# A change to a kernel

A Trainium2 kernel in raw Bass for eight cores. Each change is traced through the code before it is run; then its result is given, and at the end why.

## The inputs

From the reference program:

~~~python
D_MODEL = 2048
BATCH = 2
SEQ = 8192
DEPTH = 1
MIX_WIDTH = D_MODEL
HEAD_DIM = 128
POOL_WINDOWS = (2, 4, 8, 16)
N_POOL_GROUPS = len(POOL_WINDOWS)
POOL_WIDTH = MIX_WIDTH // 4
POOL_GROUP_DIM = POOL_WIDTH // N_POOL_GROUPS
ATTN_WIDTH = MIX_WIDTH - POOL_WIDTH
N_ATTN_HEADS = ATTN_WIDTH // HEAD_DIM
DILATION_PAIRS = ((128, 1), (512, 4), (2048, 16))
N_DIL_GROUPS = len(DILATION_PAIRS)
HEADS_PER_GROUP = N_ATTN_HEADS // N_DIL_GROUPS
BLOCK = 128
D_FF = ((8 * D_MODEL // 3 + 255) // 256) * 256
D_PLE = 256
NUM_BUCKETS = 32
MAX_EXACT = NUM_BUCKETS // 2
MAX_DISTANCE = 2048
EPS = 1e-6
NEG_INF = -1e30
IN_PROJ_WIDTH = POOL_WIDTH + 3 * ATTN_WIDTH
kernel_name = "hymba_pool_dilated_attn_swiglu_ple"
def setup_inputs(seed: int = 0) -> dict:
    key = jax.random.key(seed)
    ks = jax.random.split(key, 16)
    f32 = jnp.float32
    nrm = lambda k, shape, fan_in: jax.random.normal(k, shape, f32) * (fan_in ** -0.5)
    gain = lambda k, shape: 1.0 + 0.05 * jax.random.normal(k, shape, f32)
    return {
        "x": jax.random.normal(ks[0], (BATCH, SEQ, D_MODEL), f32),
        "p": jax.random.normal(ks[1], (DEPTH, BATCH, SEQ, D_PLE), f32),
        "rel_bias": 0.5 * jax.random.normal(ks[2], (NUM_BUCKETS, N_ATTN_HEADS), f32),
        "norm_mix_g": gain(ks[3], (DEPTH, D_MODEL)),
        "w_in": nrm(ks[4], (DEPTH, D_MODEL, IN_PROJ_WIDTH), D_MODEL),
        "pool_w": nrm(ks[5], (DEPTH, N_POOL_GROUPS, POOL_GROUP_DIM, POOL_GROUP_DIM), POOL_GROUP_DIM),
        "pool_scale": gain(ks[6], (DEPTH, POOL_WIDTH)),
        "w_out": nrm(ks[7], (DEPTH, MIX_WIDTH, D_MODEL), MIX_WIDTH),
        "norm_ffn_g": gain(ks[8], (DEPTH, D_MODEL)),
        "w_gate": nrm(ks[9], (DEPTH, D_MODEL, D_FF), D_MODEL),
        "w_up": nrm(ks[10], (DEPTH, D_MODEL, D_FF), D_MODEL),
        "w_down": nrm(ks[11], (DEPTH, D_FF, D_MODEL), D_FF),
        "norm_ple_g": gain(ks[12], (DEPTH, D_MODEL)),
        "w_ple_gate": nrm(ks[13], (DEPTH, D_MODEL, D_MODEL), D_MODEL),
        "w_ple_proj": nrm(ks[14], (DEPTH, D_PLE, D_MODEL), D_PLE),
        "final_norm_g": gain(ks[15], (D_MODEL,)),
    }
~~~

## The kernel

This version passes the check below. Parts that the changes do not touch are left out, as marked.

~~~python
import numpy as np
from contextlib import ExitStack
import concourse.bass as bass
import concourse.mybir as mybir
from concourse.bass_utils import run_bass_kernel_spmd
F32 = mybir.dt.float32
BF16 = mybir.dt.bfloat16
AF = mybir.ActivationFunctionType
ALU = mybir.AluOpType
NT = 2048
D = 2048
KC = 16
DFF = 5632
TT = 1024
EPS = 1e-6
QSCALE = float(128 ** -0.5)
NEG = -1e30
GD = (1, 4, 16)
NB = TT // 128
PARTS = ((0, 12), (12, 12), (24, 12), (36, 8))
G_FFN, G_PLE, G_FIN, G_MIX = range(4)
REGION = (1, 2, 3, 1, 0, 1, 2, 3)
RING3 = (0, 2, 3, 1)
def gate_order():
    units = [(2 * ap + e, b) for ap in range(2) for b in range(NB) for e in range(2)]
    order = []
    for n in range(len(units) + 2):
        if n < len(units):
            order.append(("pg",) + units[n])
        if n >= 2:
            order.append(("pp",) + units[n - 2])
    return order
GATES = gate_order()
class Signal:
    def __init__(self, nc, stack, name, counts):
        self.sem = stack.enter_context(nc.semaphore(name))
        self.value = 0
        self.at = counts.setdefault(name, {})
        self.counted = "end" in self.at
    def tick(self, event, by=1):
        self.value += by
        self.at[event] = self.value
        self.at["end"] = self.value
        return by
    def when(self, event="end"):
        return self.at[event] if self.counted else 1
def stream_order():
    order = [("T", 0), ("T", 1), ("V", 2, 0), ("T", 2), ("V", 2, 1), ("T", 3), ("V", 2, 2), ("V", 2, 3)]
    for j in range(4):
        order += [("K", 2, j, 0), ("T", 4 + j)]
    for c in range(1, 8):
        groups = [("K", 2, j, c) for j in range(4)]
        if c < 4:
            groups += [("V", 2, 4 * c + k) for k in range(4)]
        step = len(groups) // 4
        for n, key in enumerate(groups):
            order.append(key)
            if n % step == step - 1 and c < 7:
                order.append(("T", 4 * (c + 1) + n // step))
    order += [("V", 2, b) for b in range(16, 32)]
    return order
def head_groups(g, j):
    return [("K", g, j, c) for c in (4, 0, 1, 2, 3)] + [("Q", g, j, c) for c in range(4)]
def attention_order(g, fill, extra):
    order = []
    for k in range(36):
        order += [s for s in extra.get(k, ()) if s[0] in ("ST", "FB")]
        if 0 <= k - 2 < 32:
            order.append(("X", g, (k - 2) // 8, (k - 2) % 8))
        if 0 <= k - 4 < 32:
            order.append(("PV", g, (k - 4) // 8, (k - 4) % 8))
        if k < 32:
            order.append(("S", g, k // 8, k % 8))
        order += [s for s in extra.get(k, ()) if s[0] not in ("ST", "FB")]
        order += fill.get(k, ())
    return order
def spread(steps, slots):
    fill = {}
    for s, k in zip(steps, slots):
        fill.setdefault(k, []).append(s)
    return fill
def in_halves(steps):
    return [("H", s, part) for s in steps for part in range(2)]
def full_order():
    order = stream_order()
    order += [("Q", 2, 0, c) for c in range(4)]
    fill, extra = {}, {}
    for j in range(3):
        fill.update(spread(in_halves([("Q", 2, j + 1, c) for c in range(4)]), [8 * j + n for n in (0, 0, 1, 2, 3, 4, 5, 6)]))
    fill.update(spread(in_halves(head_groups(1, 0)), [24 + n for n in (0, 0, 1, 1, 2, 3, 3, 4, 4, 5, 6, 7, 7, 8, 9, 9, 10, 11)]))
    for j in range(4):
        extra[8 * j + 10] = [("ST", 2, j)]
    order += attention_order(2, fill, extra)
    order += [("V", 1, b) for b in range(20)]
    fill, extra = {}, {}
    for j in range(3):
        fill.update(spread(head_groups(1, j + 1), [8 * j + n for n in (0, 0, 1, 1, 2, 3, 4, 5, 6)]))
    fill.update(spread(head_groups(0, 0), (24, 25, 26, 27, 28, 31, 32, 33, 34)))
    for j in range(4):
        extra[8 * j + 10] = [("ST", 1, j)]
    order += attention_order(1, fill, extra)
    order += [("V", 0, b) for b in range(17)]
    fill, extra = {}, {}
    for j in range(3):
        fill.update(spread(head_groups(0, j + 1), [8 * j + n for n in (0, 0, 1, 1, 2, 3, 4, 5, 6)]))
    for j in range(4):
        extra.setdefault(8 * j + 10, []).append(("ST", 0, j))
        extra.setdefault(8 * j + 12, []).append(("FAC", j))
        for q in range(4):
            extra.setdefault(8 * j + 14 + q, []).append(("FB", j, q))
    pool = {
        24: [("UH",), ("U", 3, 0)], 25: [("U", 3, 1)], 26: [("U", 3, 2)], 27: [("U", 3, 3)],
        28: [("U", 2, 0), ("POST", 3, 0)], 29: [("POST", 3, 1), ("MIX", 3, 0)],
        30: [("U", 2, 1), ("POST", 3, 2), ("MIX", 3, 1)], 31: [("POST", 3, 3), ("MIX", 3, 2)],
        32: [("U", 2, 2), ("MIX", 3, 3)], 33: [("U", 2, 3)],
        34: [("U", 1, 0), ("POST", 2, 0)], 35: [("U", 1, 1), ("POST", 2, 1), ("MIX", 2, 0)],
        36: [("U", 1, 2), ("POST", 2, 2), ("MIX", 2, 1)], 37: [("U", 1, 3), ("POST", 2, 3), ("MIX", 2, 2)],
        38: [("U", 0, 0), ("MIX", 2, 3), ("POST", 1, 0)], 39: [("U", 0, 1), ("POST", 1, 1), ("MIX", 1, 0)],
        40: [("U", 0, 2), ("POST", 1, 2), ("MIX", 1, 1)], 41: [("U", 0, 3), ("POST", 1, 3), ("MIX", 1, 2)],
        42: [("MIX", 1, 3), ("POST", 0, 0), ("POST", 0, 1), ("MIX", 0, 0), ("POST", 0, 2), ("MIX", 0, 1),
             ("POST", 0, 3), ("MIX", 0, 2), ("MIX", 0, 3)],
    }
    for k in range(24, 36):
        fill.setdefault(k, []).extend(pool[k])
    order += attention_order(0, fill, extra)
    for k in range(36, 43):
        order += extra.get(k, [])
        order += pool[k]
    return order
def blocks_of(p):
    return 2 * p, 2 * p + 1
def key_tile(g, blk):
    return 2 * blk if g == 2 else blk // 4 * 5 + blk % 4 if g == 1 else blk
def value_tiles(g, blk):
    if g == 2:
        return blk, 16 + blk
    return key_tile(g, blk), key_tile(g, blk) + 1
def value_place(g, b):
    if g == 2:
        return b, b < 16, b % 16
    if g == 1:
        return (5 * b, True, b) if b < 4 else ((b - 4) // 4 * 5 + 1 + (b - 4) % 4, False, b - 4)
    return b, b == 0, b - 1
def build(counts):
    nc = bass.Bass("TRN2", target_bir_lowering=False)
    def din(name, shape):
        return nc.dram_tensor(name, shape, F32, kind="ExternalInput").ap()
    xh = din("xh", [2 * NT, D])
    pT_d = din("pT_in", [2, 128, NT])
    w_in = din("w_in", [D, 5120])
# ... lines 151 to 163 left out
    out_d = nc.dram_tensor("out", [NT, D], F32, kind="ExternalOutput").ap()
    num_d = nc.dram_tensor("num_d", [2, 4, 128, NT], F32, kind="Internal").ap()
    stat_d = nc.dram_tensor("stat_d", [3, 4, 2, 16, 128], F32, kind="Internal").ap()
    f_d = nc.dram_tensor("f_d", [4, 9, NT], BF16, kind="Internal").ap()
    mix_d = nc.dram_tensor("mix_d", [KC, 128, NT], BF16, kind="Internal").ap()
    x_halo = xh[0:NT, :].rearrange("(i r) f -> i r f", r=16)
    x_own = xh[NT:2 * NT, :].rearrange("(i r) f -> i r f", r=16)
    out_own = out_d.rearrange("(i r) f -> i r f", r=16)
    def wview(w, r0, nk, c0, ncols):
        return w[r0:r0 + nk * 128, c0:c0 + ncols].rearrange("(k p) n -> p k n", p=128)
    with ExitStack() as st:
        def sb(stack, name, shape, dt):
            return stack.enter_context(nc.sbuf_tensor(name, shape, dt))
        def signal(name):
            return Signal(nc, st, name, counts)
# ... lines 179 to 183 left out
        bank = [st.enter_context(nc.psum_tensor(f"bank{i}", [128, 512], F32)) for i in range(8)]
        wr = [None] * 4
        wr[0] = sb(st, "wr0", [128, 8192], BF16)
# ... lines 187 to 191 left out
        wr[1] = sb(st, "wr1", [128, 8192], BF16)
        with ExitStack() as sx:
            k2 = [sb(sx, f"k2_{j}", [128, 16, 2, 128], BF16) for j in range(2)]
        wr[2] = sb(st, "wr2", [128, 8192], BF16)
# ... lines 196 to 200 left out
        wr[3] = sb(st, "wr3", [128, 8192], BF16)
# ... lines 202 to 204 left out
        V = [None] * 3
# ... lines 206 to 212 left out
        with ExitStack() as sx:
            V[1] = sb(sx, "V1", [128, 20, 512], BF16)
            kb[1] = kb[3] = sb(sx, "kb1", [128, 20 * 128], BF16)
        num0 = [None] * 2
        with ExitStack() as sx:
            V[0] = sb(sx, "V0", [128, 17, 512], BF16)
# ... lines 219 to 221 left out
            low = sb(sx, "low", [128, 128], F32)
        hnT = sb(st, "hnT", [128, KC, TT], BF16)
        with ExitStack() as s2:
            with ExitStack() as sx:
# ... lines 226 to 229 left out
                t16 = sb(sx, "t16", [128, 16], F32)
            xnH = sb(s2, "xnH", [128, KC, 512], BF16)
            with ExitStack() as sx:
                x[0:2] = [sb(sx, f"x{i}", [128, D], F32) for i in range(2)]
# ... lines 234 to 237 left out
                rsx = sb(sx, "rsx", [128, 32], F32)
            mo = [None] * 2
            with ExitStack() as sx:
                mo[0] = sb(sx, "mo0", [128, NT], BF16)
# ... lines 242 to 246 left out
            P = [sb(s2, f"P{i}", [128, 512], BF16) for i in range(2)]
            PT = [sb(s2, f"PT{i}", [128, 512], BF16) for i in range(2)]
            with ExitStack() as sx:
                numq = [sb(sx, f"numq{i}", [128, 512], F32) for i in range(4)]
            num0[1] = sb(s2, "num1", [128, NT], F32)
            stat = [sb(s2, f"stat{i}", [128, 32], F32) for i in range(2)]
            stT = sb(s2, "stT", [32, 128], F32)
            uh = sb(s2, "uh", [128, 4, 16], F32)
        act = sb(st, "act", [128, 12 * TT], BF16)
        gbc = sb(st, "gbc", [128, D], F32)
        sg = [sb(st, f"sg{i}", [128, 512], F32) for i in range(3)]
        hb = [sb(st, f"hb{i}", [128, D], BF16) for i in range(2)]
        ss = sb(st, "ss", [128, 3, NB], F32)
        va = sb(st, "va", [128, 3, NB], F32)
        rs = sb(st, "rs", [128, 3, NB], F32)
        actv = act[:, :].rearrange("p (k n) -> p k n", k=12)
        pT = act[:, 8 * TT:10 * TT].rearrange("p (k n) -> p k n", k=2)
        wpp = [act[:, c0:c0 + D].rearrange("p (k n) -> p k n", k=2) for c0 in (10 * TT, 0)]
        const_sp = signal("const_sp")
        const_pool = signal("const_pool")
        const_dve = signal("const_dve")
        w_ld = [signal(f"w_ld{i}") for i in range(4)]
        x_in = [signal(f"x_in{i}") for i in range(4)]
        gmix_in = signal("gmix_in")
        mean_x = signal("mean_x")
        root_x = signal("root_x")
        hx_dve = signal("hx_dve")
        xT_act = signal("xT_act")
        xT_dve = signal("xT_dve")
        tail_pool = signal("tail_pool")
        fill = signal("fill")
        copy_act = signal("copy_act")
        copy_dve = signal("copy_dve")
        bm_in = [signal(f"bm_in{i}") for i in range(2)]
        bias_dve = signal("bias_dve")
        exp_act = signal("exp_act")
        pt_dve = signal("pt_dve")
        num_act = signal("num_act")
        num_out = [signal(f"num_out{i}") for i in range(4)]
        stat_out = signal("stat_out")
        fac_in = signal("fac_in")
# ... lines 288 to 302 left out
        wpp_in = signal("wpp_in")
        mix_in = [signal(f"mix_in{p}") for p in range(NB // 2)]
        h0_in = [signal(f"h0_in{a}") for a in range(4)]
        h_in = [signal(f"h_in{b}") for b in range(NB)]
        g_in = signal("g_in")
        p_in = signal("p_in")
        fill3 = signal("fill3")
        h_dve = signal("h_dve")
        mean_act = signal("mean_act")
        root_pool = signal("root_pool")
        gated_dve = signal("gated_dve")
        hb_dve = signal("hb_dve")
        hn_act = signal("hn_act")
        gate_act = signal("gate_act")
        prod_dve = signal("prod_dve")
        y_dve = signal("y_dve")
        o_out = [signal(f"o_out{i}") for i in range(2)]
        order = full_order()
        steps = [s[1] if s[0] == "H" else s for s in order if s[0] != "H" or s[2] == 1]
        pair_no = {s[1:]: n for n, s in enumerate(s for s in order if s[0] == "S")}
        head_no = {(g, j): (2 - g) * 4 + j for g in range(3) for j in range(4)}
        pool_no = {c: n for n, c in enumerate((3, 2, 1, 0))}
        last_pv = ("PV", 0, 3, 7)
        slot_of = {("K", 2): 0, ("V", 2): 1, ("Q", 2): 0, ("K", 1): 1, ("Q", 1): 2, ("V", 1): 0, ("K", 0): 3,
                   ("Q", 0): 0, ("V", 0): 1, ("U",): 2}
        def slab_of(s):
            return ("U",) if s[0] in ("U", "UH") else s[:2]
        def copier(s):
            if s[0] in ("Q", "U", "UH", "MIX"):
                return copy_act
            if s[0] == "ST":
                return copy_dve
            return copy_act if s[-1] % 2 == 0 else copy_dve
        last_copy = {}
        for s in steps:
            if s[0] in ("K", "Q", "V"):
                last_copy[(copier(s),) + (s[:2] if s[0] == "V" else s[:3])] = s
        def out_order(tt):
            if tt == 0:
                first = [(a, b) for a in range(2) for b in range(NB)]
            else:
                first = [(a, b) for b in range(NB) for a in range(2)]
            return first + [(a, b) for b in range(NB) for a in (2, 3)]
        slabs, groups3 = [], []
        for tt in range(NT // TT):
            slabs += [("out", tt, a) for a in range(4)]
            groups3 += [("out", tt, a, b) for a, b in out_order(tt)]
            for q, (f0, nf) in enumerate(PARTS):
                for fl in range(f0, f0 + nf):
                    if fl % 4 == 0:
# ... lines 353 to 358 left out
            groups3 += [(kind, tt, a, b) for kind, a, b in GATES]
        slab_no = {key: n for n, key in enumerate(slabs)}
        slab_last = {}
        for key in groups3:
# ... lines 363 to 368 left out
        units = [key for key in groups3 if key[0] in ("g", "pg")]
        unit_no = {key: n for n, key in enumerate(units)}
        def freed3(key):
            if key[0] in ("out", "dn"):
                return h_dve, key
            if key[0] in ("g", "pg"):
                return gate_act, key
            return (prod_dve, key) if key[0] == "u" else (gated_dve, key)
        def unit_end(unit):
            return (prod_dve, ("u",) + unit[1:]) if unit[0] == "g" else (h_dve, unit)
        place, before, reader = {}, {}, {}
        def put(key, n, sig, event):
            place[key] = n
            before[key] = reader.get(n)
            reader[n] = (sig, event)
# ... lines 384 to 408 left out
        for n, key in enumerate(groups3):
            put(key, n % 6, *freed3(key))
        def bank3(key):
            return bank[place[key]]
        def query_place(g, j, c):
            buf = qb[head_no[g, j] % 2][:, :]
            if g == 2:
                return buf.rearrange("p (r i) -> p r i", r=16)[:, :, 32 * c:32 * c + 32]
            if g == 1:
                return buf.rearrange("p (r b a i) -> p r b a i", r=4, b=4, a=4)[:, :, c, :, :]
            return buf.rearrange("p (b r i) -> p b r i", b=16, r=16)[:, 4 * c:4 * c + 4, :, :]
        def query_source(g, src):
            if g == 2:
                return src.rearrange("p (i r) -> p r i", r=16)
            if g == 1:
                return src.rearrange("p (i a r) -> p r a i", a=4, r=4)
            return src.rearrange("p (b i r) -> p b r i", b=4, r=16)
        def keys_of(g, j):
            return k2[j][:, :, :, :].rearrange("p r h i -> p (r h i)") if g == 2 else kb[head_no[g, j] - 4]
        def key_place(g, j, c):
            if g == 2:
                if c < 4:
                    return k2[j][:, 4 * c:4 * c + 4, 0, :]
                return k2[j][:, :, 1, 32 * (c - 4):32 * (c - 4) + 32]
            buf = kb[head_no[g, j] - 4]
            at = 0 if c == 4 else 1 + c
            if g == 1:
                return buf[:, :].rearrange("p (r b i) -> p r b i", r=4, b=5)[:, :, at, :]
            return buf[:, 0:128] if c == 4 else buf[:, 128 + 512 * c:640 + 512 * c]
        def key_source(g, c, src):
            if g == 2:
                return src.rearrange("p (r i) -> p r i", r=4) if c < 4 else src.rearrange("p (i r) -> p r i", r=16)
            if g == 1:
                return src.rearrange("p (i r) -> p r i", r=4)
            return src[:, 0:128] if c == 4 else src
        def sums_place(g, j, t):
            if g == 2:
                return numq[t % 4][:, :]
            if g == 1:
                return numq[t % 4][:, :].rearrange("p (a b i) -> p a b i", a=4, b=4)
            return num0[j % 2][:, :].rearrange("p (r b i) -> p r b i", r=16, i=8)[:, :, 4 * t:4 * t + 4, :]
        def sums_source(g, src):
            if g == 2:
                return src
            if g == 1:
                return src.rearrange("p (b a i) -> p a b i", a=4, b=4)
            return src.rearrange("p (b r i) -> p r b i", b=4, r=16)
        def tensor_program():
            pe = nc.tensor
            pe.wait_ge(const_pool.sem, const_pool.when("i"))
            seen = set()
            def group(key):
                if before[key]:
                    sig, event = before[key]
                    pe.wait_ge(sig.sem, sig.when(event))
                return bank[place[key]]
            def slab(s):
                key = slab_of(s)
                if key not in seen:
                    pe.wait_ge(w_ld[slot_of[key]].sem, w_ld[slot_of[key]].when(key))
                    seen.add(key)
                return wr[slot_of[key]][:, :].rearrange("p (k n) -> p k n", k=KC)
            def copied(kind, g, j=None):
                key = (kind, g) if j is None else (kind, g, j)
                for sig in (copy_act, copy_dve):
                    if (sig,) + key in last_copy:
                        pe.wait_ge(sig.sem, sig.when(last_copy[(sig,) + key]))
            def turned_x(n):
                pe.wait_ge(xT_act.sem, xT_act.when(n))
                pe.wait_ge(xT_dve.sem, xT_dve.when(n))
            for s in order:
                ks, opened = range(KC), None
                if s[0] == "H":
                    ks, opened, s = range(8 * s[2], 8 * s[2] + 8), s[2] == 1, s[1]
                if s[0] == "T":
                    n = s[1]
                    pe.wait_ge(hx_dve.sem, hx_dve.when(n))
                    for half in range(2):
                        bv = group(("T", n, half))[:, :].bitcast(BF16)
                        for k in range(8):
                            c = (8 * half + k) * 128
                            t = pe.transpose(bv[:, k * 128:(k + 1) * 128], hx[:, c:c + 128], identb[:])
                        t.then_inc(fill.sem, fill.tick(("T", n, half)))
                elif s[0] in ("K", "Q"):
                    kind, g, j, c = s
                    wv = slab(s)[:, :, j * 128:(j + 1) * 128]
                    if g == 2 and kind == "K":
                        turned_x(4 * c + 3)
                        src = xnT[:, :, REGION[c] * 512:(REGION[c] + 1) * 512]
                    elif c < 4:
                        src = xnT[:, :, c * 512:(c + 1) * 512]
                    else:
                        if s == ("K", 1, 0, 4):
                            pe.wait_ge(tail_pool.sem, tail_pool.when(15))
                        src = xnH[:, :, :] if g == 1 else xnH[:, :, 384:512]
                    bk = bank[place[s]] if opened else group(s)
                    bo = bk[:, 0:128] if g == 0 and c == 4 else bk[:, :]
                    for kc in ks:
                        t = pe.matmul(bo, wv[:, kc, :], src[:, kc], start=(kc == 0), stop=(kc == KC - 1))
                    if opened is not False:
                        t.then_inc(fill.sem, fill.tick(s))
                elif s[0] == "V":
                    _, g, b = s
                    wv = slab(s)
                    at, halo, n = value_place(g, b)
                    if g == 2:
                        turned_x(b)
                        c0 = REGION[b // 4] * 512 + b % 4 * 128
                        src = xnT[:, :, c0:c0 + 128] if halo else xnT[:, :, n:NT:16]
                    elif g == 1:
                        r, c0 = (n, 0) if halo else (n // 4, n % 4 * 512)
                        src = (xnH if halo else xnT)[:, :, c0 + r:c0 + 512:4]
                    else:
                        src = xnH[:, :, 384:512] if halo else xnT[:, :, n * 128:(n + 1) * 128]
                    bk = group(s)
                    for kc in range(KC):
                        t = pe.matmul(bk[:, :], src[:, kc], wv[:, kc, :], start=(kc == 0), stop=(kc == KC - 1))
                    t.then_inc(fill.sem, fill.tick(s))
                elif s[0] == "S":
                    _, g, j, p = s
                    if p == 0:
                        copied("Q", g, j)
                        copied("K", g, j)
                    bk = group(s)
                    keys = keys_of(g, j)
                    queries = qb[head_no[g, j] % 2]
                    for e, blk in enumerate(blocks_of(p)):
                        k0 = key_tile(g, blk) * 128
                        t = pe.matmul(bk[:, e * 256:(e + 1) * 256], queries[:, blk * 128:(blk + 1) * 128],
                                      keys[:, k0:k0 + 256], start=True, stop=True)
                    t.then_inc(fill.sem, fill.tick(s))
                elif s[0] == "X":
                    n = pair_no[s[1:]]
                    pe.wait_ge(exp_act.sem, exp_act.when(n))
                    bv = group(s)[:, :].bitcast(BF16)
                    for q in range(4):
                        t = pe.transpose(bv[:, q * 128:(q + 1) * 128], P[n % 2][:, q * 128:(q + 1) * 128], identb[:])
                    t.then_inc(fill.sem, fill.tick(s))
                elif s[0] == "PV":
# ... lines 548 to 551 left out
                    pe.wait_ge(pt_dve.sem, pt_dve.when(n))
                    sums = group(s) if p % 2 == 0 else bank[7]
                    for e, blk in enumerate(blocks_of(p)):
                        co = (p % 2 * 2 + e) * 128
                        for hh, tile in enumerate(value_tiles(g, blk)):
                            t = pe.matmul(sums[:, co:co + 128], V[g][:, tile, j * 128:(j + 1) * 128],
                                          PT[n % 2][:, e * 256 + hh * 128:e * 256 + (hh + 1) * 128],
                                          start=(hh == 0), stop=(hh == 1))
                    t.then_inc(fill.sem, fill.tick(s))
                elif s[0] == "ST":
# ... lines 562 to 564 left out
                    pe.wait_ge(exp_act.sem, exp_act.when(pair_no[g, j, 7]))
                    bk = group(s)
                    pe.transpose(bk[0:32, 0:128], stat[head_no[g, j] % 2][:, :], identf[:]
                                 ).then_inc(fill.sem, fill.tick(s))
                elif s[0] == "FB":
# ... lines 570 to 573 left out
                    for g in range(3):
                        bk = group(s + (g,))
                        pe.matmul(bk[:, :], sel[:, g, :], frow[q % 2][:, :], start=True, stop=True
                                  ).then_inc(fill.sem, fill.tick(s + (g,)))
                elif s[0] == "UH":
                    wv = slab(s)
                    bk = group(s)
                    for c in range(4):
                        for kc in range(KC):
                            t = pe.matmul(bk[:, c * 16:(c + 1) * 16], wv[:, kc, c * 128:(c + 1) * 128],
                                          xnH[:, kc, 496:512], start=(kc == 0), stop=(kc == KC - 1))
                    t.then_inc(fill.sem, fill.tick(s))
                elif s[0] == "U":
# ... lines 587 to 600 left out
            def slab3(key):
                n = slab_no[key]
                landed = w_ld[RING3[n % 4]]
                pe.wait_ge(landed.sem, landed.when(key))
                return wr[RING3[n % 4]]
            def by_token(key, src, b, wv, nk):
                bk = group(key)
                for kk in range(nk):
                    t = pe.matmul(bk[:, :], src[:, kk, :], wv[:, kk, :], start=(kk == 0), stop=(kk == nk - 1))
                t.then_inc(fill3.sem, fill3.tick(key))
            turned = [(pt_dve, "end"), (num_act, "end")]
            def turn(kind, tt, b):
                pe.wait_ge(hb_dve.sem, hb_dve.when((kind, tt, b)))
                for half in range(2):
                    for sig, event in turned[-2:]:
                        pe.wait_ge(sig.sem, sig.when(event))
                    bv = bank[6 + half][:, :].bitcast(BF16)
                    for k in range(8):
                        c = (8 * half + k) * 128
                        t = pe.transpose(bv[:, k * 128:(k + 1) * 128], hb[b % 2][:, c:c + 128], identb[:])
                    t.then_inc(fill3.sem, fill3.tick((kind, tt, b, half)))
                turned.append((hn_act, (kind, tt, b, 1)))
# ... lines 623 to 674 left out
        def scalar_program():
            sc = nc.scalar
            def mean_of_x(n):
                c = n // 4
                if c in (3, 5, 6, 7):
                    old = {3: 0, 5: 3, 6: 1, 7: 2}[c]
                    sc.wait_ge(fill.sem, fill.when(("V", 2, 4 * old + 3)))
                    sc.wait_ge(tail_pool.sem, tail_pool.when(4 * old + 3))
                sc.wait_ge(x_in[n % 4].sem, x_in[n % 4].when(n))
                c0 = REGION[c] * 512 + n % 4 * 128
                sc.activation(xnT[:, :, c0:c0 + 128], x[n % 4][:, :].rearrange("p (k n) -> p k n", k=KC), AF.Square,
                              scale=float(D ** -0.5), accum_out=ssx[:, n:n + 1]
                              ).then_inc(mean_x.sem, mean_x.tick(n))
            mean_of_x(0)
            mean_of_x(1)
            for s in steps:
# ... lines 691 to 693 left out
                    sc.wait_ge(fill.sem, fill.when(("T", n, 0)))
# ... lines 695 to 745 left out
                elif s[0] == "U":
# ... lines 747 to 750 left out
                    sc.wait_ge(fill.sem, fill.when(s))
                    sc.copy(u[:, 16 + 512 * m:528 + 512 * m], bank[place[s]][:, :]).then_inc(copy_act.sem, copy_act.tick(s))
                elif s[0] == "MIX":
                    _, c, q = s
# ... lines 755 to 769 left out
            def mean(kind, n, tt, b, after):
                sc.wait_ge(h_dve.sem, h_dve.when(after))
                if kind != "F" and b < 2:
                    sc.wait_ge(fill3.sem, fill3.when(("F" if kind == "P" else "P", tt, 6 + b, 1)))
                elif kind != "Y" and b >= 2:
                    sc.wait_ge(fill3.sem, fill3.when((kind, tt, b - 2, 1)))
                if mean_act.value:
                    sc.wait_ge(mean_act.sem, mean_act.value)
                sc.activation(hb[b % 2][:], h[:, b, :], AF.Square, scale=float(D ** -0.5),
                              accum_out=ss[:, n, b:b + 1]).then_inc(mean_act.sem, mean_act.tick((kind, tt, b)))
            def copy_turned(kind, tt, b):
                for half in range(2):
                    sc.wait_ge(fill3.sem, fill3.when((kind, tt, b, half)))
                    sc.copy(hnT[:, 8 * half:8 * half + 8, b * 128:(b + 1) * 128],
                            bank[6 + half][:, :].bitcast(BF16).rearrange("p (k n) -> p k n", k=8)
                            ).then_inc(hn_act.sem, hn_act.tick((kind, tt, b, half)))
            def nonlinear(key, func):
                u = unit_no[key]
                if u >= 3:
                    sig, event = unit_end(units[u - 3])
                    sc.wait_ge(sig.sem, sig.when(event))
                sc.wait_ge(fill3.sem, fill3.when(key))
                sc.activation(sg[u % 3][:], bank3(key)[:, :], func).then_inc(gate_act.sem, gate_act.tick(key))
# ... lines 793 to 819 left out
        def vector_program():
            ve = nc.vector
            ve.memset(minus_half[:], -0.5).then_inc(const_dve.sem, const_dve.tick("all"))
            def normed_x(n):
                if n == 0:
                    ve.wait_ge(gmix_in.sem, gmix_in.when())
                else:
                    ve.wait_ge(fill.sem, fill.when(("T", n - 1, 1)))
                ve.wait_ge(root_x.sem, root_x.when(n))
                ve.scalar_tensor_tensor(out=hx[:], in0=x[n % 4][:], scalar=rsx[:, n:n + 1], in1=gmix[:],
                                        op0=ALU.mult, op1=ALU.mult).then_inc(hx_dve.sem, hx_dve.tick(n))
            normed_x(0)
            for s in steps:
# ... lines 833 to 835 left out
                    ve.wait_ge(fill.sem, fill.when(("T", n, 1)))
# ... lines 837 to 875 left out
                elif s[0] == "ST":
# ... lines 877 to 879 left out
                    ve.wait_ge(fill.sem, fill.when(s))
                    ve.tensor_copy(stT[:, :], bank[place[s]][0:32, 0:128]).then_inc(copy_dve.sem, copy_dve.tick(s))
                elif s[0] == "FAC":
                    j = s[1]
                    def step(name):
                        return fac_dve.tick((j, name))
                    def done(name):
                        ve.wait_ge(fac_dve.sem, fac_dve.when((j, name)))
# ... lines 888 to 945 left out
                elif s[0] == "POST":
# ... lines 947 to 951 left out
                    def step(name):
                        return post_dve.tick((c, q, name))
                    def done(name):
                        ve.wait_ge(post_dve.sem, post_dve.when((c, q, name)))
# ... lines 956 to 965 left out
                    for stp in range(c + 1):
# ... lines 967 to 969 left out
                        ve.tensor_tensor(out=to[:, c0:528], in0=cur[:, c0:528], in1=cur[:, c0 - sh:528 - sh],
                                         op=ALU.add).then_inc(post_dve.sem, step(stp))
                        done(stp)
                        cur = to[:, :]
# ... lines 974 to 984 left out
                if s == ("V", 0, 16):
                    ve.wait_ge(fill.sem, fill.when(s))
                    for i in range(2):
                        t = ve.memset(frow[i][:, :], 0.0)
                    t.then_inc(frow_dve.sem, frow_dve.tick("all"))
            def add(key, a, b):
                hv = h[:, b, a * 512:(a + 1) * 512]
                ve.wait_ge(fill3.sem, fill3.when(key))
                ve.tensor_tensor(out=hv, in0=bank3(key)[:, :], in1=hv, op=ALU.add
                                 ).then_inc(h_dve.sem, h_dve.tick(key))
            def normed(kind, n, tt, b):
                if b == 0:
                    ve.wait_ge(g_in.sem, g_in.when((kind, tt)))
                ve.wait_ge(root_pool.sem, root_pool.when((kind, tt, b)))
                ve.scalar_tensor_tensor(out=hb[b % 2][:], in0=h[:, b, :], scalar=rs[:, n, b:b + 1], in1=gbc[:],
                                        op0=ALU.mult, op1=ALU.mult).then_inc(hb_dve.sem, hb_dve.tick((kind, tt, b)))
            def output(tt, b):
                if b == 0:
                    ve.wait_ge(g_in.sem, g_in.when(("Y", tt)))
                ve.wait_ge(root_pool.sem, root_pool.when(("Y", tt, b)))
                ve.scalar_tensor_tensor(out=h[:, b, :], in0=h[:, b, :], scalar=rs[:, 2, b:b + 1], in1=gbc[:],
                                        op0=ALU.mult, op1=ALU.mult).then_inc(y_dve.sem, y_dve.tick((tt, b)))
            for tt in range(NT // TT):
                for a, b in out_order(tt):
                    if tt == 0 and b == 0:
                        ve.wait_ge(h0_in[a].sem, h0_in[a].when())
                    elif tt and a == 0:
                        ve.wait_ge(h_in[b].sem, h_in[b].when(tt))
                    add(("out", tt, a, b), a, b)
                    if a == 3 and b >= 1:
                        normed("F", 0, tt, b - 1)
                normed("F", 0, tt, NB - 1)
                for q, (f0, nf) in enumerate(PARTS):
                    for fl in range(f0, f0 + nf):
                        for s in range(2):
# ... lines 1020 to 1026 left out
                    for ap in range(2):
                        for b in range(NB):
                            for a in (2 * ap, 2 * ap + 1):
                                add(("dn", tt, q, a, b), a, b)
                            if q == 3 and ap == 1 and b >= 1:
                                normed("P", 1, tt, b - 1)
                normed("P", 1, tt, NB - 1)
                for ap in range(2):
                    for b in range(NB):
                        for a in (2 * ap, 2 * ap + 1):
# ... lines 1037 to 1042 left out
                                             ).then_inc(gated_dve.sem, gated_dve.tick(kp))
                            ve.wait_ge(gated_dve.sem, gated_dve.when(kp))
                            ve.tensor_tensor(out=hv, in0=t[:], in1=hv, op=ALU.add
                                             ).then_inc(h_dve.sem, h_dve.tick(kg))
                        if ap == 1 and b >= 2:
                            output(tt, b - 2)
                output(tt, NB - 2)
                output(tt, NB - 1)
        def pool_program():
            po = nc.gpsimd
            def load_in(key, *waits):
                for sig, event in waits:
                    po.wait_ge(sig.sem, sig.when(event))
                c0 = 0 if key == ("U",) else 512 * (1 + "QKV".index(key[0]) * 3 + key[1])
                landed = w_ld[slot_of[key]]
                po.dma_start(out=wr[slot_of[key]][:, :].rearrange("p (k n) -> p k n", k=KC),
                             in_=wview(w_in, 0, KC, c0, 512)).then_inc(landed.sem, landed.tick(key, 16))
            po.dma_start(out=identb[:], in_=ident_d).then_inc(const_pool.sem, const_pool.tick("i", 16))
            load_in(("V", 2))
            load_in(("K", 2))
            po.wait_ge(const_dve.sem, const_dve.when())
            def tail(n):
                c0 = REGION[n // 4] * 512 + n % 4 * 128
                po.wait_ge(xT_act.sem, xT_act.when(n))
                po.wait_ge(xT_dve.sem, xT_dve.when(n))
                po.tensor_copy(xnH[:, :, n:512:16], xnT[:, :, c0 + 96:c0 + 128]
                               ).then_inc(tail_pool.sem, tail_pool.tick(n))
            for n in range(32):
                po.wait_ge(mean_x.sem, mean_x.when(n))
                po.tensor_scalar(vax[:, n:n + 1], ssx[:, n:n + 1], EPS, None, ALU.add
                                 ).then_inc(root_x.sem, root_x.tick(("+", n)))
                po.wait_ge(root_x.sem, root_x.when(("+", n)))
                po.tensor_tensor(out=rsx[:, n:n + 1], in0=vax[:, n:n + 1], in1=minus_half[:], op=ALU.pow
                                 ).then_inc(root_x.sem, root_x.tick(n))
                if 3 <= n < 19:
                    tail(n - 3)
            po.wait_ge(const_pool.sem, const_pool.when("i"))
            po.dma_start(out=sel[:], in_=sel_d).then_inc(const_pool.sem, const_pool.tick("s", 16))
            load_in(("Q", 2), (fill, ("K", 2, 3, 7)))
            load_in(("K", 1), (fill, ("V", 2, 31)))
            load_in(("Q", 1), (fill, ("S", 2, 1, 7)))
            load_in(("V", 1), (fill, ("Q", 2, 3, 3)))
            load_in(("K", 0), (fill, ("S", 2, 3, 7)))
            load_in(("Q", 0), (fill, ("V", 1, 19)))
            load_in(("V", 0), (fill, ("K", 1, 3, 3)))
            load_in(("U",), (fill, ("Q", 1, 3, 3)))
            def load_wpp(tt, half):
                po.dma_start(out=wpp[half], in_=wview(w_pp, 0, 2, half * TT, TT)
                             ).then_inc(wpp_in.sem, wpp_in.tick((tt, half), 16))
            def roots(kind, n, tt):
                for b in range(NB):
                    po.wait_ge(mean_act.sem, mean_act.when((kind, tt, b)))
                    po.tensor_scalar(va[:, n, b:b + 1], ss[:, n, b:b + 1], EPS, None, ALU.add
                                     ).then_inc(root_pool.sem, root_pool.tick(("+", kind, tt, b)))
                    po.wait_ge(root_pool.sem, root_pool.when(("+", kind, tt, b)))
                    po.tensor_tensor(out=rs[:, n, b:b + 1], in0=va[:, n, b:b + 1], in1=minus_half[:], op=ALU.pow
                                     ).then_inc(root_pool.sem, root_pool.tick((kind, tt, b)))
            for n, key in enumerate(slabs):
                slot = RING3[n % 4]
                if key == ("g", key[1], 1):
                    roots("F", 0, key[1])
# ... lines 1104 to 1117 left out
                else:
                    po.wait_ge(fill3.sem, fill3.when(slab_last[slabs[n - 4]]))
                landed, tt = w_ld[slot], key[1]
                if key[0] == "out":
                    src, nk = wview(w_out, 0, KC, key[2] * 512, 512), KC
# ... lines 1123 to 1139 left out
                po.dma_start(out=wr[slot][:, 0:nk * 512].rearrange("p (a b) -> p a b", a=nk), in_=src
                             ).then_inc(landed.sem, landed.tick(key, 16))
                if n == 0:
                    po.wait_ge(fill.sem, fill.when(("UH",)))
                    po.dma_start(out=poolw[:], in_=poolw_d).then_inc(poolw_in.sem, poolw_in.tick("all", 16))
                if n < 4:
                    po.wait_ge(fill.sem, fill.when(("U", 0, 3)))
                    po.dma_start(out=h[:, :, n * 512:(n + 1) * 512], in_=x_own[:, 0:NB, n * 512:(n + 1) * 512]
                                 ).then_inc(h0_in[n].sem, h0_in[n].tick("all", 16))
                if n == 3:
                    for s in end2:
                        po.wait_ge(s.sem, s.when())
            roots("Y", 2, NT // TT - 1)
        def sync_program():
            sy = nc.sync
            def load_x(n):
                if n >= 4:
                    sy.wait_ge(hx_dve.sem, hx_dve.when(n - 4))
                src = x_halo[:, n, :] if n < 16 else xh[n * 128:(n + 1) * 128, :]
                sy.dma_start(out=x[n % 4][:], in_=src).then_inc(x_in[n % 4].sem, x_in[n % 4].tick(n, 16))
            load_x(0)
            sy.dma_start(out=gmix[:], in_=gbc_d[G_MIX]).then_inc(gmix_in.sem, gmix_in.tick("all", 16))
            for n in range(1, 4):
                load_x(n)
# ... lines 1164 to 1168 left out
            def load_bm(m):
                g, j = heads[m]
                if m < 2:
                    sy.wait_ge(fill.sem, fill.when(("T", 31, 1)))
                else:
                    sy.wait_ge(bias_dve.sem, bias_dve.when(pair_no[heads[m - 2] + (7,)]))
                sy.dma_start(out=bm[m % 2][:], in_=bias_d[g, j]).then_inc(bm_in[m % 2].sem, bm_in[m % 2].tick(m, 16))
            def load_sums(j, q):
                if (j, q) >= (0, 2):
                    prev = (j, q - 2) if q >= 2 else (j - 1, q + 2)
                    sy.wait_ge(fin_dve.sem, fin_dve.when(prev + (2,)))
                sy.dma_start(out=nums[q % 2][:], in_=num_d[:, j, :, q * 512:(q + 1) * 512].rearrange("g p n -> p g n")
                             ).then_inc(nums_in[q % 2].sem, nums_in[q % 2].tick((j, q), 16))
                sy.dma_start(out=frow[q % 2][0:9, :], in_=f_d[j, :, q * 512:(q + 1) * 512]
                             ).then_inc(frow_in[q % 2].sem, frow_in[q % 2].tick((j, q), 16))
            load_bm(0)
            load_bm(1)
            for s in steps:
# ... lines 1187 to 1207 left out
                        sy.wait_ge(fill.sem, fill.when(("V", 0, 16)))
# ... lines 1209 to 1246 left out
                elif s == ("UH",):
                    sy.wait_ge(fill.sem, fill.when(s))
                    sy.dma_start(out=rcnt[:], in_=rcnt_d).then_inc(rcnt_in.sem, rcnt_in.tick("all", 16))
                elif s[0] == "MIX" and s[2] == 3:
                    c = s[1]
# ... lines 1252 to 1263 left out
            def load_h(tt, b):
                sy.dma_start(out=h[:, b, :], in_=x_own[:, tt * NB + b, :]).then_inc(h_in[b].sem, h_in[b].tick(tt, 16))
            def load_mix(tt, pair):
                c0 = tt * TT + pair * 256
                sy.wait_ge(fill3.sem, fill3.when(("pg", tt - 1, 3, 2 * pair + 1)))
                sy.dma_start(out=hnT[:, :, pair * 256:(pair + 1) * 256],
                             in_=mix_d[:, :, c0:c0 + 256].rearrange("k p n -> p k n")
                             ).then_inc(mix_in[pair].sem, mix_in[pair].tick(tt, 16))
            def load_gain(n, event):
                sy.dma_start(out=gbc[:], in_=gbc_d[n]).then_inc(g_in.sem, g_in.tick(event, 16))
# ... lines 1274 to 1301 left out
def _bucket(n):
    n = np.asarray(n, dtype=np.int32)
    nf = np.maximum(n, 1).astype(np.float32)
    large = 16 + (np.log(nf / np.float32(16)) / np.float32(np.log(2048 / 16)) * np.float32(16)).astype(np.int32)
    large = np.minimum(large, 31)
    return np.where(n < 16, n, large)
def _positions(g):
    p = np.arange(128)
    if g == 2:
        return p
    return 4 * (p % 32) + p // 32 if g == 1 else 16 * (p % 8) + p // 8
# ... lines 1313 to 1324 left out
        bk = _bucket(np.maximum(off, 0) * GD[g])
# ... lines 1326 to 1359 left out
_NC_CACHE = {}
def _get_nc():
    if "nc" not in _NC_CACHE:
        counts = {}
        build(counts)
        _NC_CACHE["nc"] = build(counts)
    return _NC_CACHE["nc"]
def kernel(**inputs):
    maps = _host_inputs(inputs)
    nc = _get_nc()
    res = run_bass_kernel_spmd(nc, maps, core_ids=list(range(8)))
    out = np.zeros((2, 4 * NT, D), np.float32)
    for c in range(8):
        b, qd = c // 4, c % 4
        out[b, qd * NT:(qd + 1) * NT] = np.asarray(res.results[c]["out"], dtype=np.float32)
    return out
~~~

## The check

Each version is built for the chip and then run in the instruction-level simulator with its race detector on. The run must end, and the outputs must be finite and agree with the reference within bounds. A version can fail by a data race, a semaphore race, a deadlock, NaN or inf, wrong values, a read of memory that it has not written, or a refusal by the build. The simulator fills memory that was never written with NaN and refuses most reads of bytes that still belong to an earlier tile. The race detector takes semaphore waits and drains, with what follows from them, as order. Queue order serves between TensorE's matmuls and transposes, except in the row-tile case below; on another engine it does not order a compute instruction's write after an earlier compute instruction's read, whatever the distance. It also counts as data races, when nothing orders them, two engines on one PSUM bank and 32-partition quadrant, reads included; two matmuls from different row tiles of one tiling mode into one bank and quadrant; and two Pool instructions in which different Q7 cores both read or both write the same 16 partitions, the cores being counted from each operand's start partition. A wait on an engine's compute instruction covers its earlier compute instructions. Most reads of SBUF or PSUM bytes last written under another tensor's name are refused, padding included.

## Change 1, to the kernel above

~~~diff
--- before.py
+++ after.py
@@ -44,10 +44,12 @@
         return by
     def when(self, event="end"):
         return self.at[event] if self.counted else 1
+def in_parts(steps):
+    return [("H", s, part, 4) for part in range(4) for s in steps]
 def stream_order():
-    order = [("T", 0), ("T", 1), ("V", 2, 0), ("T", 2), ("V", 2, 1), ("T", 3), ("V", 2, 2), ("V", 2, 3)]
-    for j in range(4):
-        order += [("K", 2, j, 0), ("T", 4 + j)]
+    order = [("T", n) for n in range(4)] + in_parts([("V", 2, n) for n in range(4)])
+    for n, s in enumerate(in_parts([("K", 2, j, 0) for j in range(4)])):
+        order += [s, ("T", 4 + n // 4)] if n % 4 == 3 else [s]
     for c in range(1, 8):
         groups = [("K", 2, j, c) for j in range(4)]
         if c < 4:
@@ -80,7 +82,7 @@
         fill.setdefault(k, []).append(s)
     return fill
 def in_halves(steps):
-    return [("H", s, part) for s in steps for part in range(2)]
+    return [("H", s, part, 2) for s in steps for part in range(2)]
 def full_order():
     order = stream_order()
     order += [("Q", 2, 0, c) for c in range(4)]
@@ -266,6 +268,7 @@
         const_pool = signal("const_pool")
         const_dve = signal("const_dve")
         w_ld = [signal(f"w_ld{i}") for i in range(4)]
+        piece_in = {(kind, n): signal(f"piece_{kind}{n}") for kind in "VK" for n in range(4)}
         x_in = [signal(f"x_in{i}") for i in range(4)]
         gmix_in = signal("gmix_in")
         mean_x = signal("mean_x")
@@ -318,7 +321,7 @@
         y_dve = signal("y_dve")
         o_out = [signal(f"o_out{i}") for i in range(2)]
         order = full_order()
-        steps = [s[1] if s[0] == "H" else s for s in order if s[0] != "H" or s[2] == 1]
+        steps = [s[1] if s[0] == "H" else s for s in order if s[0] != "H" or s[2] == s[3] - 1]
         pair_no = {s[1:]: n for n, s in enumerate(s for s in order if s[0] == "S")}
         head_no = {(g, j): (2 - g) * 4 + j for g in range(3) for j in range(4)}
         pool_no = {c: n for n, c in enumerate((3, 2, 1, 0))}
@@ -477,9 +480,14 @@
                 pe.wait_ge(xT_act.sem, xT_act.when(n))
                 pe.wait_ge(xT_dve.sem, xT_dve.when(n))
             for s in order:
-                ks, opened = range(KC), None
+                ks, first, last = range(KC), True, True
                 if s[0] == "H":
-                    ks, opened, s = range(8 * s[2], 8 * s[2] + 8), s[2] == 1, s[1]
+                    _, s, part, n = s
+                    ks = range(KC // n * part, KC // n * (part + 1))
+                    first, last = part == 0, part == n - 1
+                    if n == 4:
+                        pe.wait_ge(piece_in[s[0], part].sem, piece_in[s[0], part].when())
+                        seen.add(s[:2])
                 if s[0] == "T":
                     n = s[1]
                     pe.wait_ge(hx_dve.sem, hx_dve.when(n))
@@ -501,11 +509,11 @@
                         if s == ("K", 1, 0, 4):
                             pe.wait_ge(tail_pool.sem, tail_pool.when(15))
                         src = xnH[:, :, :] if g == 1 else xnH[:, :, 384:512]
-                    bk = bank[place[s]] if opened else group(s)
+                    bk = group(s) if first else bank[place[s]]
                     bo = bk[:, 0:128] if g == 0 and c == 4 else bk[:, :]
                     for kc in ks:
                         t = pe.matmul(bo, wv[:, kc, :], src[:, kc], start=(kc == 0), stop=(kc == KC - 1))
-                    if opened is not False:
+                    if last:
                         t.then_inc(fill.sem, fill.tick(s))
                 elif s[0] == "V":
                     _, g, b = s
@@ -520,10 +528,11 @@
                         src = (xnH if halo else xnT)[:, :, c0 + r:c0 + 512:4]
                     else:
                         src = xnH[:, :, 384:512] if halo else xnT[:, :, n * 128:(n + 1) * 128]
-                    bk = group(s)
-                    for kc in range(KC):
+                    bk = group(s) if first else bank[place[s]]
+                    for kc in ks:
                         t = pe.matmul(bk[:, :], src[:, kc], wv[:, kc, :], start=(kc == 0), stop=(kc == KC - 1))
-                    t.then_inc(fill.sem, fill.tick(s))
+                    if last:
+                        t.then_inc(fill.sem, fill.tick(s))
                 elif s[0] == "S":
                     _, g, j, p = s
                     if p == 0:
@@ -1058,8 +1067,12 @@
                 po.dma_start(out=wr[slot_of[key]][:, :].rearrange("p (k n) -> p k n", k=KC),
                              in_=wview(w_in, 0, KC, c0, 512)).then_inc(landed.sem, landed.tick(key, 16))
             po.dma_start(out=identb[:], in_=ident_d).then_inc(const_pool.sem, const_pool.tick("i", 16))
-            load_in(("V", 2))
-            load_in(("K", 2))
+            for key in (("V", 2), ("K", 2)):
+                slot, c0 = slot_of[key], 512 * (1 + "QKV".index(key[0]) * 3 + 2)
+                for n in range(4):
+                    po.dma_start(out=wr[slot][:, n * 2048:(n + 1) * 2048].rearrange("p (k n) -> p k n", k=4),
+                                 in_=wview(w_in, n * 512, 4, c0, 512)
+                                 ).then_inc(piece_in[key[0], n].sem, piece_in[key[0], n].tick("all", 16))
             po.wait_ge(const_dve.sem, const_dve.when())
             def tail(n):
                 c0 = REGION[n // 4] * 512 + n % 4 * 128
~~~

### Trace

1. The diff, hunk by hunk.
- `in_parts` emits `("H", s, part, 4)`, part outermost; `stream_order` puts T0..T3 first, then 16 V parts, then 16 K parts with T4..T7 after every fourth.
- `in_halves` gains a fourth field, 2.
- `piece_in`: eight new semaphores, keys V/K by 0..3.
- `steps` keeps an H when `s[2] == s[3] - 1`.
- The PE loop unpacks H into `ks, first, last` and waits on pieces when `n == 4`; the K/Q and V arms take the bank by `first` and tick by `last`.
- Pool: the two `load_in` calls for V2 and K2 become eight DMAs of 2048 columns into `wr[1]` and `wr[0]`.

2. Python level. `_, s, part, n = s` reads the tuple before rebinding, so `s` becomes the inner key. For `("H", ("V",2,1), 3, 4)`: `ks = range(12,16)`, `first` False, `last` True. For a half `("H", s, 1, 2)`: `range(8,16)`, last. For a plain step all 16 chunks run, with both flags True, as before. Every printed maker of an H is `in_parts` or `in_halves`, both with four fields. `n` is assigned again before use in the T, V and X arms. Closed.

3. Do the pieces hold what each part reads? DMA n writes columns n·2048..(n+1)·2048, seen as 4 × 512, which are chunks 4n..4n+3 of the `k=KC` view. Its source is `wview(w_in, n * 512, 4, c0, 512)`, rows n·512..n·512+511. For V2, c0 = 512·(1+6+2) = 4608; `load_in` gave 512·(1+2·3+2), the same. For K2, 512·(1+3+2) = 3072 in both. Part p reads `ks` 4p..4p+3, exactly piece p. First: rows 0..511; last: rows 1536..2047, columns 6144..8191. The fp32 to bf16 cast stays on the GpSimd queue, where the Trainium skill on DMA puts casts.

4. Are reads ordered after the pieces? Each n == 4 part waits `piece_in[s[0], part]` for its end value, 16. One DMA per semaphore, so 16 means all landed and no other DMA can fill the count. `seen.add(s[:2])` marks ("V",2) at part 0, before pieces 1..3 have landed; could a whole step skip a wait? The first whole V is ("V",2,4) in c = 1, after V part 3 has waited on pieces 0..3. The first whole K is ("K",2,0,1), after all K parts. PE has waited on all four by then.

5. The removed ticks. `load_in(("V",2))` and `load_in(("K",2))` had ticked `w_ld[1]` and `w_ld[0]`. The waits on those keys were in `slab`, now skipped through `seen`. The next users, Q2 in slot 0 and K1 in slot 1, each now tick their semaphore to 16, and `when(key)` is recounted by the first `build`. Q2 still overwrites slot 0 only after `fill ("K",2,3,7)`, which covers all K2 matmuls, themselves after the pieces. Closed.

6. The orders run by hand. PE: T0 T1 T2 T3; V0..V3 part 0; parts 1, 2, 3; K0..K3 part 0, T4; part 1, T5; part 2, T6; part 3, T7. `steps`, which the copy engines follow: T0..T3, V0..V3, T4, T5, T6, K0..K3, T7. The ticks on `fill` fall in that same order, since an H ticks only on its last part. The wait counts are therefore consistent.

7. Deadlock through hx? PE's T4 needs `hx_dve` 4. The seam after vector's T copies is partly left out; the printed `normed_x(n)` waits T(n−1,1) and `root_x` n. T3 is issued before any V part, so normed_x(4) does not need V weights. T7 needs hx 7, which needs T6, issued before it. `x` slots: `load_x(8)` needs hx 4. The moved V groups give nothing that T0..T3 wait for. The exact places of the scalar calls to `mean_of_x` are left out.

8. Do four groups open together disturb each other? Part 0 opens V0..V3, then part 1 continues each with `start=(kc == 0)` False. The PSUM page says `first_mm` clears bits over the whole bank on the written quadrants, so two of these in one bank would lose sums. `place` for stream keys is set in lines left out (384 to 408). What is printed: each V is a [128,512] fp32 output, filling a bank, so a group has a bank to itself; four consecutive groups must have four banks in the rotation. Whether they have is unseen.

9. Can a K part 0 wait on something later in PE order? `before[K]` is the reader of the bank's previous user in the order that `put` is called. If T halves and K groups shared one rotation over `steps`, K2 could follow T4 in a bank, and PE would wait at K2 part 0 for a T4 copy whose transposes come later: a hang. If T has its own banks, `before[K]` is a V copy or none, and V0..V3 finish before the K parts, with their copies ahead of T4 in `steps`. A printed hint: phase 3 turns into `bank[6 + half]` and first waits on the last `pt_dve` and `num_act`, so banks 6 and 7 have dedicated kinds of use there. The existing halves also open a Q before an X, PV or S that `steps` lists ahead of that Q, which favours separate rotations. This is left out, and so not counted as a fault.

10. Overwriting xnT. `mean_of_x(12)` writes region 1 after `fill ("V",2,3)` and tail 3. K(2,j,0) also reads region 1 and ends after V3. T7 follows all K parts on PE, and matmuls complete in program order, so a scalar wait on T8 or later covers them; `mean_of_x(12)` needs x 12, whose load needs hx_dve 8, hence T7 done, hence K(2,3,0) done. That chain runs `fill ("T",7,1)` → normed_x(8) → load_x(12) → `x_in`. Ordered by semaphores.

11. V reads. `turned_x(b)` is called in every part, V3 needing copies of T3, issued earlier; K parts need `turned_x(3)`. The copiers act by parity of the last index as before, and `last_copy` comes from `steps`, in which K and V keep their relative order. For their banks, plain K groups at c = 1 wait for copies of earlier groups; those of the K groups at c = 0 come after T6 in `steps` and need only K part 3. No cycle.

12. Pool: the eight DMAs are issued with no wait ahead, into bytes nothing wrote before. The later Pool code keeps its order. No SBUF growth; eight more semaphores.

13. Weighing. Piece layout, waits, ticks and region reuse all close on printed lines. The riskiest new access is the part-wise accumulation in four PSUM banks with transposes between; `bk = group(s) if first else bank[place[s]]` closes the bank reuse, provided the unseen rotation keeps T and the projections apart. If it does not, a hang would be met. The forecast is a pass.

Verdict before the run: it passes the check (chance of passing: 77 in 100).

### Result

The version passed the check. It also gave the right result on a Trainium2 chip.

## Why change 1 passed

A near version failed with a semaphore race:

~~~text
SemaphoreRace: PE (I-118) waits for semaphore $104 w_ld1 >= 16, which can be met by Pool (I-24067) (incremented it to 16) and also by Pool (I-24070) (incremented it to 64): on hardware the wait may pass after either.
~~~

From that version to this one:

~~~diff
--- before.py
+++ after.py
@@ -269,4 +269,5 @@
         const_dve = signal("const_dve")
         w_ld = [signal(f"w_ld{i}") for i in range(4)]
+        piece_in = {(kind, n): signal(f"piece_{kind}{n}") for kind in "VK" for n in range(4)}
         x_in = [signal(f"x_in{i}") for i in range(4)]
         gmix_in = signal("gmix_in")
@@ -486,6 +487,5 @@
                     first, last = part == 0, part == n - 1
                     if n == 4:
-                        landed = w_ld[slot_of[s[:2]]]
-                        pe.wait_ge(landed.sem, landed.when((s[:2], part)))
+                        pe.wait_ge(piece_in[s[0], part].sem, piece_in[s[0], part].when())
                         seen.add(s[:2])
                 if s[0] == "T":
@@ -1072,5 +1072,6 @@
                 for n in range(4):
                     po.dma_start(out=wr[slot][:, n * 2048:(n + 1) * 2048].rearrange("p (k n) -> p k n", k=4),
-                                 in_=wview(w_in, n * 512, 4, c0, 512)).then_inc(w_ld[slot].sem, w_ld[slot].tick((key, n), 16))
+                                 in_=wview(w_in, n * 512, 4, c0, 512)
+                                 ).then_inc(piece_in[key[0], n].sem, piece_in[key[0], n].tick("all", 16))
             po.wait_ge(const_dve.sem, const_dve.when())
             def tail(n):
~~~

The place that could most easily break is the semaphore of the eight piece DMAs. Pool issues four of them into one slot with no wait between, and PE waits for the first piece while the others may be in flight. Here each piece has its own semaphore: `piece_in = {(kind, n): signal(f"piece_{kind}{n}") for kind in "VK" for n in range(4)}`, and PE waits with `pe.wait_ge(piece_in[s[0], part].sem, piece_in[s[0], part].when())`, which is 16, a count only that DMA makes.

The near version ticked `w_ld[slot].tick((key, n), 16)` four times, to 16, 32, 48 and 64. The message shows the result: PE's wait for `w_ld1 >= 16` can be met by the Pool DMA counted to 16 or by the one counted to 64. The Trainium skill's DMA page gives the chip's side: completion is not in issue order, and two DMAs in flight on one semaphore can fill each other's count, so 16 need not mean piece 0.

The later use of `w_ld` also holds. Slot 1 next ticks for K1, whose `load_in(("K", 1), (fill, ("V", 2, 31)))` waits until PE has finished V2, so after every piece wait.

The trace in hindsight. Step 4 decided it: "One DMA per semaphore, so 16 means all landed and no other DMA can fill the count." Step 3's addresses recount correctly: c0 is 4608 for V2 and 3072 for K2, with 2048 columns and 512 rows a piece. Step 5's reuse of the slots holds.

Steps 8 and 9 rested on the left-out bank placement; the pass settles for the simulator that the rotation neither hangs nor loses sums, and the correct chip run agrees for values. Step 7 rested partly on left-out scalar lines. Step 13 ranked the PSUM accumulation as riskiest, while the near version broke at the piece semaphores, which step 4 had closed.

To carry over. When one weight load is split into several DMAs issued without waits between them, and the reader waits for single pieces, check that each piece in flight has a semaphore of its own.
